# A change to a kernel

A Trainium2 kernel in raw Bass. Each change is traced through the code before it is run; then its result is given, and at the end why.

## The inputs

From the reference program:

~~~python
D_MODEL = 1024
BATCH = 1
SEQ = 2048
DEPTH = 2
DEC_BATCH = 8
DEC_SEQ = 4
PAST_LEN = 2048
PAGE_SIZE = 128
A_HEADS = 8
A_KV_HEADS = 2
A_GROUP = A_HEADS // A_KV_HEADS
A_HEAD_DIM = 64
WINDOW = 128
A_ROT_DIM = A_HEAD_DIM // 4
ROPE_THETA_A = 500000.0
B_HEADS = 4
B_DK = 128
B_DV = 128
RET_CHUNK = 128
ROPE_THETA_B = 10000.0
EPS = 1e-6
A_WIDTH = A_HEADS * A_HEAD_DIM
A_KV_WIDTH = A_KV_HEADS * A_HEAD_DIM
B_QK_WIDTH = B_HEADS * B_DK
B_V_WIDTH = B_HEADS * B_DV
MIX_WIDTH = A_WIDTH + B_V_WIDTH
SPLITS = (A_WIDTH, A_KV_WIDTH, A_KV_WIDTH, A_WIDTH, B_QK_WIDTH, B_QK_WIDTH, B_V_WIDTH, B_V_WIDTH)
IN_WIDTH = A_WIDTH + 2 * A_KV_WIDTH + A_WIDTH + 2 * B_QK_WIDTH + 2 * B_V_WIDTH
kernel_name = 'hymba_swa_sink_retention_step'
_drawn_inputs = setup_inputs
def setup_inputs(seed: int = 0) -> dict:
    key = jax.random.key(seed)
    ks = jax.random.split(key, 11)
    w_buf = min(WINDOW, PAST_LEN)
    f32 = jnp.float32
    return {
        'x_prompt': jax.random.normal(ks[0], (BATCH, SEQ, D_MODEL), f32),
        'x_sample': jax.random.normal(ks[1], (DEC_BATCH, DEC_SEQ, D_MODEL), f32),
        'cache_swa_k': jax.random.normal(ks[2], (DEPTH, DEC_BATCH, w_buf, A_KV_HEADS, A_HEAD_DIM), f32),
        'cache_swa_v': jax.random.normal(ks[3], (DEPTH, DEC_BATCH, w_buf, A_KV_HEADS, A_HEAD_DIM), f32),
        'state_ret': 0.5 * jax.random.normal(ks[4], (DEPTH, DEC_BATCH, B_HEADS, B_DK, B_DV), f32),
        'w_in': jax.random.normal(ks[5], (DEPTH, D_MODEL, IN_WIDTH), f32) * (D_MODEL ** -0.5),
        'w_out': jax.random.normal(ks[6], (DEPTH, MIX_WIDTH, D_MODEL), f32) * (MIX_WIDTH ** -0.5),
        'norm_g': 1.0 + 0.02 * jax.random.normal(ks[7], (DEPTH, D_MODEL), f32),
        'q_norm_g': 1.0 + 0.02 * jax.random.normal(ks[8], (DEPTH, A_HEAD_DIM), f32),
        'k_norm_g': 1.0 + 0.02 * jax.random.normal(ks[9], (DEPTH, A_HEAD_DIM), f32),
        'sinks': 0.5 * jax.random.normal(ks[10], (DEPTH, A_HEADS), f32),
    }
def setup_inputs(seed=0):
    import zlib
    import numpy as np
    out = dict(_drawn_inputs(seed))
    spreads = {}
    factors = {'q_norm_g': 8.0, 'sinks': 47.389}
    for name, (base, spread) in spreads.items():
        noise = np.random.default_rng([zlib.crc32(name.encode()), seed]).standard_normal(out[name].shape)
        drawn = base * np.exp(spread * noise) if base else spread * noise
        out[name] = jnp.asarray(drawn.astype(out[name].dtype))
    for name, factor in factors.items():
        out[name] = (out[name] * factor).astype(out[name].dtype)
    return out
~~~

## The kernel

This version passes the check below. Parts that the changes do not touch are left out, as marked.

~~~python
import concourse.bass as bass
from concourse import mybir
from contextlib import ExitStack
F32 = mybir.dt.float32
F16 = mybir.dt.float16
BF16 = mybir.dt.bfloat16
I32 = mybir.dt.int32
U16 = mybir.dt.uint16
ALU = mybir.AluOpType
ACT = mybir.ActivationFunctionType
AX = mybir.AxisListType
D_MODEL, SEQ, DEPTH, DEC_BATCH, DEC_SEQ, PAST = 1024, 2048, 2, 8, 4, 2048
# ... lines 13 to 20 left out
STEPS = TILES + 1
NS = DEC_BATCH * DEC_SEQ
ROWS = SEQ + NS
A_W, KV_W, B_W = A_HEADS * A_DIM, A_KV * A_DIM, B_HEADS * DK
# ... lines 25 to 106 left out
        self.sample = self.fixed and c == at
        self.first = self.fixed and c == (1 if at == 0 else 0)
# ... lines 109 to 111 left out
        self.c, self.i, self.at = c, i, at
# ... lines 113 to 118 left out
CV0 = 7
def mid(c, i=0):
    return Step(c, i, SAMPLE_AT)
# ... lines 122 to 130 left out
def early(c, i=0):
# ... lines 132 to 134 left out
def trunk(nc, x_prompt, x_sample, cache_k, cache_v, state_ret, w_in, w_out, norm_g, q_g, k_g, sinks,
          rope_ap, rope_as, rope_bp, rope_bs, mask_a, mask_s, decay, decay_s, cols, ident,
          y_p, y_s, nk_p, nv_p, nst_p, nk_s, nv_s, nst_s, mixed):
    with ExitStack() as ctx:
# ... lines 139 to 169 left out
        mq, mqq, minv, mdd = sb("mq", [P, 1]), sb("mqq", [P, 2]), sb("minv", [P, 2]), sb("mdd", [P, 2])
        xss, xms, xy, xt = (sb(n, [P, m]) for n, m in (("xss", 2), ("xms", 2), ("xy", 4), ("xt", 2)))
        ck = r1[:, 0:1024].rearrange("p (b c) -> p b c", c=KV_W)
        cv = r1[:, 1024:2048].rearrange("p (b c) -> p b c", c=KV_W)
# ... lines 174 to 209 left out
        pe_piece, act_piece, dve_piece = sem("pe_piece"), sem("act_piece"), sem("dve_piece")
# ... lines 211 to 213 left out
        a_qk, a_tk, a_te = sem("a_qk_ready"), sem("a_transposed"), sem("a_transposes_out")
# ... lines 215 to 225 left out
        ckv_ld, sts_ld = sem("cache_loaded"), sem("sample_state_loaded")
        mx_ld, x_ld = (sem("mixed_loaded0"), sem("mixed_loaded1")), (sem("x_loaded0"), sem("x_loaded1"))
        y_out = (sem("y_out0"), sem("y_out1"))
        o_sc, o_ms, o_tm, o_hi, o_lo = (sem(n) for n in (
            "o_scale", "o_scaled", "o_transposed", "o_hi", "o_lo"))
        h_sq, h_rs, h_xn, h_t, h_hi, h_lo = (sem(n) for n in (
# ... lines 232 to 236 left out
        ch_ou, ch_p, ch_h = sem("chain_o_unscale"), sem("chain_prologue"), sem("chain_h")
# ... lines 238 to 268 left out
        def piece(ph, L, s, p):
            if s.sample:
                return L * PIECES + PIECE0[ph] + 2 * s.at
            n = 3 if ph == "A" else 2
            if s.fixed and s.c < s.at:
                return L * PIECES + PIECE0[ph] + s.c * n + p
            return L * PIECES + PIECE0[ph] + 1 - n + s.v * n + p
# ... lines 276 to 295 left out
        def wparts(L, kind, k=KT, c=0):
# ... lines 297 to 328 left out
        def _(pe):
            def proj(ph, L, s, p, k0, k1):
# ... lines 331 to 333 left out
                if k0 == 0:
                    pe.wait_ge(dve_piece, j)
                    if ph == "O" and p == 0:
                        pe.wait_ge(o_lo, L * STEPS + s.v + 1)
                    if ph == "A" and p == 0:
                        pe.wait_ge(h_lo, L * STEPS + s.v + 1)
                for k in range(k0, k1):
                    for part, wpart in ((0, 0), (0, 1), (1, 0)):
                        if ph == "O":
# ... lines 343 to 351 left out
            def proj_sample(ph, L):
                s = Step(0) if ph == "A" else mid(SAMPLE_AT)
                j0 = piece(ph, L, s, 0)
                pe.wait_ge(dve_piece, j0 + 1 if ph == "A" else j0)
                if ph == "O":
                    pe.wait_ge(o_lo, L * STEPS + s.v + 1)
                if ph == "A":
                    pe.wait_ge(h_lo, L * STEPS + SAMPLE_AT + 1)
                for k in range(KT):
                    for part, wpart in ((0, 0), (0, 1), (1, 0)):
                        lhs = mT[s.par][:, k, part, 0:NS] if ph == "O" else hT[:, part, k, SEQ:SEQ + NS]
# ... lines 363 to 372 left out
            def a_T(L, s):
                if s.sample:
                    pe.wait_ge(a_qk, an(L, s) + 1)
                    alone(pe, ckv_ld, (L + 1) * 32)
                    pe.wait_ge(h_lo, (L + 1) * STEPS)
# ... lines 378 to 386 left out
                else:
                    if s.first:
                        pe.wait_ge(a_po, 2 * an(L, s))
                    pe.wait_ge(a_qk, an(L, s) + 1)
                    if not s.first:
# ... lines 392 to 397 left out
            def cached_keys(g):
                for q in range(DEC_BATCH):
                    last = nc.tensor.transpose(XX[q // 4][0:A_DIM, (q % 4) * P:(q % 4 + 1) * P],
                                               ck[:, q, g * A_DIM:(g + 1) * A_DIM], eye[:, :])
                return last
            def a_S(L, s, g):
# ... lines 404 to 429 left out
            def a_PT(L, s, g):
                if s.sample and g == 0:
                    pe.wait_ge(s_ce, L + 1)
                pe.wait_ge(a_ex, 2 * an(L, s) + g + 1)
                for q in range(8):
                    last = nc.tensor.transpose(XX[q // 4][:, (q % 4) * P:(q % 4 + 1) * P],
                                               prob[:, q * P:(q + 1) * P], eye[:, :])
                if s.sample:
                    last = nc.tensor.transpose(TK[0:NS, P:2 * P], prob[:, KEYS:KEYS + NS], eye[:, :])
                last.then_inc(a_pt, 1)
            def a_PV(L, s, g):
                n = an(L, s)
                if s.sample:
                    pe.wait_ge(a_po, 2 * n + g + 1)
                else:
                    pe.wait_ge(a_pl, 2 * tn(L, s) + g + 1)
                if not (s.sample and g == 0):
                    pe.wait_ge(a_mx, 2 * n + g)
                if s.sample:
                    for q in range(DEC_BATCH):
                        nc.tensor.matmul(OB[:, 0:A_DIM], pT[:, q * P:(q + 1) * P],
                                         cv[:, q, g * A_DIM:(g + 1) * A_DIM], start=(q == 0), stop=False)
                    o = A_W + KV_W + g * A_DIM
                    last = nc.tensor.matmul(OB[:, 0:A_DIM], pT[0:NS, KEYS:KEYS + P],
                                            land[0:NS, 0, o:o + A_DIM], start=False, stop=True)
                else:
                    for h in range(A_GROUP):
                        for q in range(2):
                            o = (h * 2 + q) * P
                            for e, ve in ((0, 0), (0, 1), (1, 0)):
                                last = nc.tensor.matmul(OB[:, h * A_DIM:(h + 1) * A_DIM], pT16[:, e, o:o + P],
                                                        v16[:, q, ve, h // 2 * A_DIM:(h // 2 + 1) * A_DIM],
                                                        start=(q == 0 and e == ve), stop=(q == 1 and e == 1))
                last.then_inc(a_pv, 1)
# ... lines 464 to 470 left out
            def b_ST(ph, L, s):
                r = s.rows
                if s.fixed and s.c == s.at + 1:
                    pe.wait_ge(b_su, bn(ph, L, s))
                pe.wait_ge(b_te, bn(ph, L, s) + 1)
                for h in range(2):
                    last = nc.tensor.matmul(S0[0:r, h * r:(h + 1) * r], qkT[:, (2 + h) * r:(3 + h) * r],
                                            qkT[:, h * r:(h + 1) * r], start=True, stop=True)
                last.then_inc(b_st, 1)
            def b_OS(ph, L, s):
# ... lines 481 to 483 left out
                if ph == "B0" and s.first:
# ... lines 485 to 491 left out
                for h in range(2):
                    v = land[0:r, b, 512 + h * P:512 + (h + 1) * P]
                    nc.tensor.matmul(OB[0:r, h * P:(h + 1) * P], stm[0:r, h * r:(h + 1) * r], v,
                                     start=True, stop=s.first)
# ... lines 496 to 499 left out
                    elif not s.first:
# ... lines 501 to 517 left out
            def o_Tm(L, s):
                if s.fixed and s.c == SAMPLE_AT + 1:
                    pe.wait_ge(o_lo, L * STEPS + s.v)
                alone(pe, o_ms, L * STEPS + s.v + 1)
                tr8(msc, m_banks(s), s.rows).then_inc(o_tm, 1)
            def h_T(L, s):
                n = hn(L, s)
                if not pro(L):
                    pe.wait_ge(h_lo, n)
                elif not (s.fixed and s.c < 2):
                    pe.wait_ge(h_lo, s.v - 1)
                alone(pe, h_xn, n + 1)
                tr8(xn_of(L, s), h_banks(L, s), s.rows).then_inc(h_t, 1)
            def step2(ph, L, s, f):
                for p in range(2):
                    for half in range(2):
                        proj(ph, L, s, p, half * KT // 2, (half + 1) * KT // 2)
                        for work in f[2 * p + half]:
                            work()
# ... lines 537 to 547 left out
                proj("A", L, s, 2, 3 * q, KT)
            def a_work(L, s, old=True):
                late = old and not (s - 2).sample
                def f0():
                    if old:
# ... lines 553 to 567 stand in the diff
                    a_S(L, s - 1, 1)
                return [f0, f1, f2, f3]
            def b_work(ph, L, s):
                return [[lambda: b_T(ph, L, s - 1)], [lambda: b_ST(ph, L, s - 1)],
                        [lambda: b_OS(ph, L, s - 1)], []]
# ... lines 573 to 579 left out
            def layer(L, last):
                E, F = Step(STEPS - 1), mid(STEPS - 1)
                T0, T1, S, T2 = (mid(c) for c in range(4))
                if not last:
                    pe.wait_ge(h_lo, (L + 1) * STEPS)
# ... lines 585 to 593 left out
                pe.wait_ge(w_lo, wparts(L, "B0"))
                step2("B0", L, T0, [
                    [lambda: a_PV(L, E - 1, 0), lambda: a_T(L, E), lambda: a_PT(L, E - 1, 1)],
                    [lambda: a_PV(L, E - 1, 1), lambda: a_S(L, E, 0)],
                    [],
# ... lines 599 to 606 stand in the diff
                        pe.wait_ge(w_lo, wparts(L, "B1"))
                        step2("B1", L, T0, b_work("B0", L, F + 1))
                        step2("B1", L, T1, b_work("B1", L, T1))
                    proj_sample(ph, L)
                    b_T(ph, L, T1)
                    step2(ph, L, T2, [
                        [lambda: b_ST(ph, L, T1)],
                        [lambda: b_OS(ph, L, T1), lambda: b_T(ph, L, S)],
                        [lambda: b_ST(ph, L, S)],
                        [lambda: b_OS(ph, L, S)]])
                    step2(ph, L, mid(4), b_work(ph, L, mid(4)))
                    with pe.Fori(0, (STEPS - 5) // 2 - hb(ph)) as i:
                        for c in (5, 6):
                            step2(ph, L, mid(c, i), b_work(ph, L, mid(c, i)))
                step2("B1", L, F - 1, b_work("B1", L, F - 1))
                step2("B1", L, F, [
                    [lambda: b_T("B1", L, F - 1)],
                    [lambda: b_ST("B1", L, F - 1), lambda: o_Tm(L, T0)],
                    [lambda: b_OS("B1", L, F - 1)],
                    [lambda: b_T("B1", L, F)]])
                pe.wait_ge(w_lo, wparts(L, "O"))
                step2("O", L, T0, [
                    [lambda: b_ST("B1", L, F), lambda: o_Tm(L, T1)],
                    [lambda: b_OS("B1", L, F)], [], []])
                def o_h(s):
                    return [] if last else [lambda: h_T(L, s)]
                def o_work(s):
# ... lines 634 to 641 stand in the diff
                step2("O", L, F - 1, o_work(F - 1))
                step2("O", L, F, o_work(F))
            with pe.Fori(0, DEPTH - 1) as L:
                layer(L, False)
            layer(DEPTH - 1, True)
        @block.vector
        def _(v):
# ... lines 649 to 664 left out
            def w_top(L, kind):
                n = 2 * wn(L, kind)
                v.wait_ge(ch_wm, n + 1)
                V.tensor_tensor(w_mx[:, :], w_mx[:, :], ones[:, :] if kind == "O" else g_cur[:, :],
# ... lines 669 to 676 left out
            def w_scale(L, kind):
# ... lines 678 to 681 left out
                V.tensor_scalar(w_gs[:, :], ones[:, :] if kind == "O" else g_cur[:, :], w_s[:, 0:1], None,
                                ALU.mult).then_inc(w_sc, 1)
                c = cs[kind]
                ch(V.tensor_scalar(c[:, 0:1], w_q[:, :], 1.0 if kind == "O" else 1.0 / H_SCALE, None, ALU.mult))
# ... lines 686 to 695 left out
            def w_gain(layer):
                src = g_all[:, layer, :] if isinstance(layer, int) else \
                    g_all[:, bass.ds(layer, 1), :].rearrange("p o k -> p (o k)")
                return V.tensor_copy(g_cur[:, :], src)
            def a_land_q(L, s):
# ... lines 701 to 707 left out
                if not s.sample:
                    last.then_inc(dve_piece, 1)
                V.tensor_reduce(ss[0:r, 0:8], sq[0:r, 0:A_W].rearrange("p (h d) -> p h d", d=A_DIM),
                                AX.X, ALU.add)
            def a_land_k(L, s):
# ... lines 713 to 721 left out
                if not s.sample:
                    last.then_inc(dve_piece, 1)
# ... lines 724 to 729 left out
            def a_rotate(L, s, ch):
# ... lines 731 to 733 left out
                tab = t_ras[0:r, :, :] if s.sample else (
                    t_rap[:, s.tile, :, :] if s.fixed else
                    t_rap[:, bass.ds(s.tile, 1), :, :].rearrange("p o c d -> p (o c) d"))
# ... lines 737 to 746 left out
                V.tensor_tensor(xb, rp1[0:r, :, 1, :], rp2[0:r, :, 0, :], ALU.add).then_inc(a_qk, 1)
# ... lines 748 to 754 left out
            def gate(ph, L, s, p, n, col):
# ... lines 756 to 762 left out
                V.scalar_tensor_tensor(out=th, in0=th, scalar=1.0, in1=src,
                                       op0=ALU.add, op1=ALU.mult).then_inc(dve_piece, 1)
# ... lines 765 to 783 left out
            def a_softmax(L, s, g):
# ... lines 785 to 799 left out
                else:
                    m = t_ma[:, 2 if s.first else s.par, :].bitcast(BF16)
# ... lines 802 to 845 left out
            def b_rope(ph, L, s):
                r, b = s.rows, lpar(ph, s)
                v.wait_ge(pe_piece, piece(ph, L, s, 0) + 1)
                tab = t_rbs[0:r, :, :] if s.sample else (
                    t_rbp[:, s.tile, :, :] if s.fixed else
                    t_rbp[:, bass.ds(s.tile, 1), :, :].rearrange("p o c d -> p (o c) d"))
# ... lines 852 to 862 left out
                else:
# ... lines 864 to 869 left out
                    last.then_inc(dve_piece, 1)
                    v.wait_ge(dve_piece, piece(ph, L, s, 0) + 2)
# ... lines 872 to 931 left out
            def o_scale(L, s):
                r, b = s.rows, s.par
                ch = Chain(v, ch_om, 2, L * STEPS + s.v)
                v.wait_ge(mx_ld[b], 16 * (L * (9 - b) + s.half + 1))
                ch(V.tensor_reduce(mq[0:r, :], mxt[0:r, b, :], AX.X, ALU.max, apply_absolute_value=True))
                ch(V.tensor_scalar(mqq[0:r, b:b + 1], mq[0:r, :], TOP, TINY, ALU.mult, ALU.max))
                V.reciprocal(minv[0:r, b:b + 1], mqq[0:r, b:b + 1]).then_inc(o_sc, 1)
                ch.end()
            def o_unscale(L, s):
                r, b = s.rows, s.par
                ch = Chain(v, ch_ou, 1, L * STEPS + s.v)
                ch(V.tensor_scalar(mdd[0:r, b:b + 1], mqq[0:r, b:b + 1], cs["O"][0:r, 0:1], None, ALU.mult))
                ch.end()
            def lo(ready, n, banks, r, dst):
                for q, bk in enumerate(banks):
                    v.wait_ge(ready, n + q + 1)
                    src = bk[:, :].rearrange("p (k t) -> p k t", t=P)[:, :, 0:r]
                    last = V.tensor_tensor(dst(1, q), src, dst(0, q), ALU.subtract)
                return last
            def o_mlo(L, s):
                m = mT[s.par]
                lo(o_hi, 2 * (L * STEPS + s.v), m_banks(s), s.rows,
                   lambda e, q: m[:, 4 * q:4 * q + 4, e, 0:s.rows]).then_inc(o_lo, 1)
            def h_lo_part(L, s):
                lo(h_hi, 2 * hn(L, s), h_banks(L, s), s.rows,
                   lambda e, q: hT[:, e, 4 * q:4 * q + 4, hcols(s)]).then_inc(h_lo, 1)
            def o_add(L, s, p):
                r, b = s.rows, s.par
                v.wait_ge(pe_piece, piece("O", L, s, p) + 1)
                if p == 0:
                    v.wait_ge(x_ld[b], 16 * (L * (9 - b) + s.half + 1))
                if s.sample:
                    for j in range(2 * p, 2 * p + 2):
                        x = xt_[0:r, b, j * 256:(j + 1) * 256]
                        last = V.scalar_tensor_tensor(out=x, in0=quarter("O", j)[:, 0:256], scalar=mdd[0:r, b:b + 1],
                                                      in1=x, op0=ALU.mult, op1=ALU.add)
                    if p == 1:
                        last.then_inc(dve_piece, 1)
                    return
                x = xt_[0:r, b, p * 512:(p + 1) * 512]
                V.scalar_tensor_tensor(out=x, in0=bank("O", s, p)[0:r, :], scalar=mdd[0:r, b:b + 1], in1=x,
                                       op0=ALU.mult, op1=ALU.add).then_inc(dve_piece, 1)
            def h_rstd(L, s):
                r, b = s.rows, s.par
                ch = Chain(v, ch_h, 1 + RSQRT_LINKS, L * STEPS + s.v)
                v.wait_ge(h_sq, hn(L, s) + 1)
                ch(V.tensor_scalar(xms[0:r, 0:1], xss[0:r, 0:1], 1.0 / D_MODEL, EPS, ALU.mult, ALU.add))
                y = xy[0:r, b:b + 1]
                rsqrt(ch, xms[0:r, 0:1], y, xt[0:r, 0:1])
                V.tensor_scalar(y, y, H_SCALE, None, ALU.mult).then_inc(h_rs, 1)
                ch.end()
# ... lines 983 to 991 left out
            E = Step(STEPS - 1)
            v.sem_inc(dve_piece, 1)
# ... lines 994 to 1004 left out
            for j in range(1, PAIRS + 1):
# ... lines 1006 to 1009 left out
                h_lo_part(-1, Step(2 * j - 2))
                h_lo_part(-1, Step(2 * j - 1))
# ... lines 1012 to 1020 left out
            h_lo_part(-1, E)
            v.wait_ge(c_ld, CONST_LOADS * 16)
            def layer(L, last):
                v.wait_ge(qk_ld, 32 * (L + 1))
                by_batch = sk_all[:, bass.ds(L, 1), :].rearrange("p o (g b h) -> p (o b) g h", g=A_KV, h=2)
# ... lines 1026 to 1028 left out
                V.tensor_copy(sks[:, :], sks_all[:, bass.ds(L, 1), :].rearrange("p o k -> p (o k)"))
                V.tensor_scalar(nsks[:, :], sks_all[:, bass.ds(L, 1), :].rearrange("p o k -> p (o k)"), -1.0,
# ... lines 1031 to 1066 left out
                for c in range(CV0):
# ... lines 1068 to 1075 left out
                with v.Fori(0, KT // 2) as i:
                    for c in (0, 1):
                        a_step(Step(CV0 + c, i), c + 2 * i)
                for c in range(CV0 + KT, STEPS):
                    a_step(Step(c))
                T0, T1, S, T2 = (mid(c) for c in range(4))
                F = mid(STEPS - 1)
                a_lo(L, E)
                a_plo(L, E - 1, 1)
                a_mix(L, E - 1, 1)
                a_vcopy(L, E)
                a_softmax(L, E, 0)
                V.memset(r1[:, 2048:2048 + 2 * 288], 0.0)
                b_rope("B0", L, T0)
                a_plo(L, E, 0)
                a_softmax(L, E, 1)
                gate("B0", L, T0, 1, 256, 768)
                a_mix(L, E, 0)
                b_rope("B0", L, T1)
                a_plo(L, E, 1)
                b_decay("B0", L, T0)
                a_mix(L, E, 1)
                gate("B0", L, T1, 1, 256, 768)
                b_state("B0", L, T0)
                b_mix("B0", L, T0)
                def b_step(ph, s, k=None):
                    nxt = "B1" if ph == "B0" else "O"
# ... lines 1103 to 1111 left out
                for ph, nxt in (("B0", "B1"), ("B1", "O")):
                    if ph == "B1":
                        b_decay("B0", L, F)
                        b_rope("B1", L, T0)
                        b_state("B0", L, F)
                        b_mix("B0", L, F)
                        gate("B1", L, T0, 1, 256, 768)
                        b_step("B1", T1)
                    b_rope(ph, L, S)
                    gate(ph, L, S, 1, 256, 768)
                    b_decay(ph, L, T1)
                    b_vbd(ph, L, S)
                    b_state(ph, L, T1)
                    b_mix(ph, L, T1)
                    b_decay(ph, L, S)
                    b_rope(ph, L, T2)
                    gate(ph, L, T2, 1, 256, 768)
                    for q in range(4):
                        w_absmax(L, nxt, q)
                    b_state(ph, L, S)
                    b_mix(ph, L, S)
                    for c in range(4, CV0):
                        b_step(ph, mid(c))
# ... lines 1135 to 1141 left out
                    with v.Fori(0, KT // 2) as i:
                        for c in (0, 1):
                            b_step(ph, mid(CV0 + c, i), c + 2 * i)
# ... lines 1145 to 1147 left out
                for s in (T0, T1):
                    o_scale(L, s)
                    o_unscale(L, s)
                b_decay("B1", L, F - 1)
                b_rope("B1", L, F)
                o_mlo(L, T0)
# ... lines 1154 to 1167 stand in the diff
                        v.wait_ge(dve_piece, piece("O", L, s - 1, 1) + 2)
                        o_unscale(L, s + 1)
                        o_mlo(L, s + 1)
                    if k is not None:
                        w_low(L + 1, "A", k, 0)
                    if not (s.fixed and s.c >= STEPS - 2):
                        o_scale(L, s + 2)
                    o_add(L, s, 0)
                    if k is not None:
                        w_low(L + 1, "A", k, 1)
                    if not last:
                        h_lo_part(L, s - 1)
                    o_add(L, s, 1)
                    if k is not None:
                        w_low(L + 1, "A", k, 2)
                o_step(T1)
                v.wait_ge(dve_piece, piece("O", L, T1, 1) + 2)
                o_unscale(L, T2)
                o_mlo(L, T2)
                if not last:
                    h_rstd(L, T1)
# ... lines 1189 to 1200 stand in the diff
                    if not last and c == 5:
                        w_top(L + 1, "A")
                    if not last and c == 6:
                        w_scale(L + 1, "A")
                with v.Fori(0, KT // 2) as i:
                    for c in (0, 1):
                        o_step(mid(CV0 + c, i), None if last else c + 2 * i)
                o_step(F - 1)
                o_step(F)
                if not last:
                    h_rstd(L, F)
                    h_lo_part(L, F)
# ... lines 1213 to 1216 left out
        def _(act):
            A = nc.scalar
            def w_high(L, kind, k, c):
                act.wait_ge(w_sc, wn(L, kind) + 1)
                done = wparts(L, kind, k, c)
                if not isinstance(done, int) or done > 0:
                    act.wait_ge(w_lo, done)
                A.activation(w16(kind, k, c, 0), raw(kind, k, c), ACT.Copy,
                             scale=w_gs[:, run(k, 1)]).then_inc(w_hi, 1)
# ... lines 1226 to 1231 stand in the diff
                r, b, c = s.rows, s.par, cs["A"]
                act.wait_ge(pe_piece, piece("A", L, s, 1) + 1)
                if s.fixed and s.c == 2:
                    act.wait_ge(kvs_out, (L + 1) * 256)
# ... lines 1236 to 1242 left out
            def a_tanh(L, s):
                r = s.rows
                act.wait_ge(pe_piece, piece("A", L, s, 2) + 1)
                src, c = (quarter("A", 2), cs["A"][2 * NS:3 * NS, :]) if s.sample else (bank("A", s, 2), cs["A"])
                A.activation(land[0:r, s.par, A_W + 2 * KV_W:], src[0:r, :], ACT.Tanh,
                             scale=c[0:r, 1:2]).then_inc(act_piece, 1)
            def a_tout(L, s):
                act.wait_ge(a_tk, an(L, s) + 1)
                if s.sample:
                    A.activation(qT[0:A_DIM, 0:A_HEADS * NS], TK[0:A_DIM, 0:A_HEADS * NS], ACT.Copy)
                    A.activation(knew[0:A_DIM, :, :].rearrange("p g n -> p (g n)"),
                                 TK[0:A_DIM, A_HEADS * NS:(A_HEADS + A_KV) * NS], ACT.Copy)
                    last = cached_keys_out()
                else:
                    A.activation(kT_hi[:, s.par, :], S0[:, 0:P], ACT.Copy, scale=qk_s[:, 1:2])
                    A.activation(qT16[:, 0, :], TK[:, :], ACT.Copy, scale=qk_s[:, 0:1]).then_inc(qk_hi, 1)
                    return
                last.then_inc(a_te, 1)
# ... lines 1261 to 1287 left out
            def b_vg(ph, L, s):
                r, b, c = s.rows, lpar(ph, s), cs[ph]
                act.wait_ge(pe_piece, piece(ph, L, s, 1) + 1)
# ... lines 1291 to 1326 left out
            def o_mscale(L, s):
                r, b, n = s.rows, s.par, L * STEPS + s.v
                act.wait_ge(o_sc, n + 1)
                if not s.sample:
                    act.wait_ge(o_tm, n)
                A.activation(msc[0:r, :], mxt[0:r, b, :], ACT.Copy, scale=minv[0:r, b:b + 1]).then_inc(o_ms, 1)
            def hi(banks, r, dst, ready):
                for q, bk in enumerate(banks):
                    src = bk[:, :].rearrange("p (k t) -> p k t", t=P)[:, :, 0:r]
                    A.activation(dst(q), src, ACT.Copy).then_inc(ready, 1)
            def o_mhi(L, s):
                act.wait_ge(o_tm, L * STEPS + s.v + 1)
                m = mT[s.par]
                hi(m_banks(s), s.rows, lambda q: m[:, 4 * q:4 * q + 4, 0, 0:s.rows], o_hi)
            def h_squares(L, s):
                r = s.rows
                if pro(L):
                    act.wait_ge(x4_ld[s.ring], 16 * (s.turn + 1))
                    x, out, col = x4[0:r, s.ring, :], xsq, 0 if s.par or s.sample else 1
                    if not s.sample:
                        act.wait_ge(h_sq, s.v)
                else:
                    act.wait_ge(dve_piece, piece("O", L, s, 1) + 2)
                    x, out, col = xt_[0:r, s.par, :], xn, 0
                    act.wait_ge(h_t, hn(L, s))
                A.activation(out[0:r, :], x, ACT.Square, accum_out=xss[0:r, col:col + 1]).then_inc(h_sq, 1)
            def h_norm(L, s):
                r, col = s.rows, s.par
                x = xt_[0:r, s.par, :]
                if pro(L):
                    x, col = x4[0:r, s.ring, :], 0 if s.sample else (2, 3, 0, 1)[(s.c - 1) % 4]
                    if not (s.fixed and s.c < 2):
                        act.wait_ge(h_t, s.v - 1)
                act.wait_ge(h_rs, hn(L, s) + 1)
                A.activation(xn_of(L, s)[0:r, :], x, ACT.Copy, scale=xy[0:r, col:col + 1]).then_inc(h_xn, 1)
            def h_hi_part(L, s):
                act.wait_ge(h_t, hn(L, s) + 1)
                hi(h_banks(L, s), s.rows, lambda q: hT[:, 0, 4 * q:4 * q + 4, hcols(s)], h_hi)
            E = Step(STEPS - 1)
            act.wait_ge(init, 1)
            h_squares(-1, early(0))
            h_norm(-1, early(0))
            h_squares(-1, early(1))
            h_squares(-1, early(2))
            for j in range(1, TILES // 2 + 1):
                h_norm(-1, early(2 * j - 1))
                if j < TILES // 2:
                    h_squares(-1, early(2 * j + 1))
                    h_squares(-1, early(2 * j + 2))
                h_hi_part(-1, early(2 * j - 2))
                h_norm(-1, early(2 * j))
                h_hi_part(-1, early(2 * j - 1))
# ... lines 1379 to 1381 left out
                            w_high(0, "A", q, c)
            h_hi_part(-1, E)
            def layer(L, last):
                def a_step(s, k=None):
                    tail, old = not s.sample, not (s.fixed and s.c < 2)
# ... lines 1387 to 1397 stand in the diff
                    if tail:
                        a_exp(L, s - 1, 0)
                        if (s - 1).sample:
                            act.wait_ge(s_ct, L + 1)
                            cached_keys_out().then_inc(s_ce, 1)
# ... lines 1403 to 1405 left out
                    if tail:
                        a_exp(L, s - 1, 1)
                    a_tanh(L, s)
                for c in range(CV0):
                    a_step(Step(c))
                with act.Fori(0, KT // 2) as i:
                    for c in (0, 1):
                        a_step(Step(CV0 + c, i), c + 2 * i)
                for c in range(CV0 + KT, STEPS):
                    a_step(Step(c))
                a_tout(L, E)
                a_pout(L, E - 1, 1)
                a_exp(L, E, 0)
                a_pout(L, E, 0)
                T0, T1, S, T2 = (mid(c) for c in range(4))
                F = mid(STEPS - 1)
                b_vg("B0", L, T0)
                a_exp(L, E, 1)
                b_tout("B0", L, T0)
                a_pout(L, E, 1)
                b_vg("B0", L, T1)
                b_squares("B0", L, T0)
                def b_step(ph, s, k=None):
                    nxt = "B1" if ph == "B0" else "O"
# ... lines 1430 to 1436 left out
                for ph in ("B0", "B1"):
                    if ph == "B1":
                        b_tout("B0", L, F)
                        b_squares("B0", L, F)
                        b_vg("B1", L, T0)
                        b_step("B1", T1)
                    act.wait_ge(b_mx, bn(ph, L, T0) + 1)
                    b_vg(ph, L, S)
                    b_tout(ph, L, T1)
                    b_squares(ph, L, T1)
                    b_tout(ph, L, S)
                    act.wait_ge(b_mx, bn(ph, L, T1) + 1)
                    b_vg(ph, L, T2)
                    b_squares(ph, L, S)
                    for c in range(4, CV0):
                        b_step(ph, mid(c))
                    with act.Fori(0, KT // 2) as i:
                        for c in (0, 1):
                            b_step(ph, mid(CV0 + c, i), c + 2 * i)
# ... lines 1456 to 1458 left out
                o_mscale(L, T0)
                b_tout("B1", L, F - 1)
                o_mhi(L, T0)
                o_mscale(L, T1)
# ... lines 1463 to 1466 left out
                o_mhi(L, T1)
                o_mscale(L, S)
                if not last:
                    act.wait_ge(st_out, (L + 1) * 64 + 64)
                def o_step(s, k=None):
                    if not last:
                        h_squares(L, s - 1)
                    if not (s.fixed and s.c == STEPS - 1):
                        o_mhi(L, s + 1)
                    if k is not None:
                        w_high(L + 1, "A", k, 0)
                    if not last:
                        h_norm(L, s - 1)
                    if not (s.fixed and s.c >= STEPS - 2):
                        o_mscale(L, s + 2)
                    if k is not None:
                        w_high(L + 1, "A", k, 1)
                    if not last:
                        h_hi_part(L, s - 1)
                    if k is not None:
                        w_high(L + 1, "A", k, 2)
                o_step(T1)
                o_mhi(L, T2)
                if not last:
# ... lines 1491 to 1499 stand in the diff
                        o_step(mid(CV0 + c, i), None if last else c + 2 * i)
                o_step(F - 1)
                o_step(F)
                if not last:
                    h_squares(L, F)
                    h_norm(L, F)
                    h_hi_part(L, F)
# ... lines 1507 to 1510 left out
        def _(pool):
            G = nc.gpsimd
            def share_max(L, kind):
                alone(pool, w_max, wn(L, kind) + 1)
                G.partition_all_reduce(w_am[:, :], w_m1[:, :], P, bass.bass_isa.ReduceOp.max).then_inc(w_all, 1)
# ... lines 1516 to 1520 left out
            def layer(L, last):
                for kind, after in (("B0", "A"), ("B1", "B0"), ("O", "B1"), ("A", "O"))[:3 if last else 4]:
                    nl = L + 1 if kind == "A" else L
                    pool.wait_ge(dve_piece, L * PIECES + PIECE0[after] + 1)
# ... lines 1525 to 1530 left out
        def _(sp):
            def xs(s, prompt, sample):
                return sample if s.sample else (
                    prompt[s.col:s.col + P, :] if s.fixed else prompt[bass.ds(s.col, P), :])
            def load_x(L, s, prompt, sample):
                sp.dma_start(xt_[0:s.rows, s.par, :], xs(s, prompt, sample)).then_inc(x_ld[s.par], 16)
            def mixed_rows(s):
                return slice(s.col, s.col + s.rows) if s.fixed else bass.ds(s.col, P)
# ... lines 1539 to 1547 left out
            def load_mixed(L, s):
                p = s.par
                if s.fixed and s.c <= SAMPLE_AT:
                    for c in (1, 2):
                        sp.wait_ge(mix_out[c % 2], 16 * mix_count("B1", L, mid(c)) + 16)
                else:
                    sp.wait_ge(mix_out[p], 16 * mix_count("B1", L, s) + 16)
                    sp.wait_ge(mix_out[1 - p], 16 * (L * MIX_OUT[1 - p] + MIX_OUT0["B1"][1 - p]) + 16)
                sp.dma_start(mxt[0:s.rows, p, :], mixed[mixed_rows(s), :]).then_inc(mx_ld[p], 16)
            def load_states(ph, L):
                for h in range(2):
                    src = state_ret[bass.ds(L, 1), :, 2 * hb(ph) + h, :, :].rearrange("o b k v -> k (o b) v")
# ... lines 1560 to 1564 left out
            def load_gains(layer):
                one = slice(layer, layer + 1) if isinstance(layer, int) else bass.ds(layer, 1)
# ... lines 1567 to 1572 left out
            for c in range(4):
                load_early(early(c))
# ... lines 1575 to 1577 left out
            for c in range(4, 8):
                next_early(early(c))
# ... lines 1580 to 1589 left out
            with nc.allow_non_contiguous_dma(reason="small gains and sinks"):
                load_gains(0)
                each = -(-len(loads) // (STEPS - 8))
                for c in range(8, STEPS):
                    next_early(early(c))
                    for dst, src in loads[(c - 8) * each:(c - 7) * each]:
                        sp.dma_start(dst, src).then_inc(c_ld, 16)
            sp.dma_start(ys, xp).then_inc(xy_cp, 16)
            sp.dma_start(ysm, xsm).then_inc(xy_cp, 16)
            for o, i in ((nk_s, cache_k), (nv_s, cache_v)):
# ... lines 1600 to 1612 stand in the diff
                        sp.dma_start(o[bass.ds(L, 1), q, WINDOW - DEC_SEQ:WINDOW].rearrange("o w g d -> (o w) (g d)"),
                                     land[q * DEC_SEQ:(q + 1) * DEC_SEQ, 0, c0:c0 + KV_W]).then_inc(kvs_out, 16)
                store_mix("A", L, Step(0))
                load_states("B0", L)
                store_mix("A", L, Step(1))
# ... lines 1618 to 1620 left out
                        store_mix("A", L, Step(c, i))
                for o, c0 in ((nk_p, A_W), (nv_p, A_W + KV_W)):
                    sp.dma_start(at(o).rearrange("o n w g d -> (o n w) (g d)"),
                                 land[:, E.par, c0:c0 + KV_W]).then_inc(kv_out, 16)
                if not last:
# ... lines 1626 to 1631 stand in the diff
                    for h in range(2):
                        sp.wait_ge(b_su, bn(ph, L, S) + 1)
                        dst = at(nst_s)[:, :, 2 * hb(ph) + h, :, :].rearrange("o b k v -> k (o b) v")
                        sp.dma_start(dst, stS[:, h, :, :]).then_inc(sts_out, 16)
                    store_mix(ph, L, S)
# ... lines 1637 to 1639 left out
                    else:
                        load_mixed(L, T0)
                        load_mixed(L, T1)
                        sp.wait_ge(xy_cp, 32)
                        load_x(L, T0, ys, ysm)
# ... lines 1645 to 1650 stand in the diff
                        load_x(L, T1, ys, ysm)
                    sp.wait_ge(b_su, bn(ph, L, F) + 1)
                    for h in range(2):
# ... lines 1654 to 1662 stand in the diff
                    sp.wait_ge(dve_piece, piece("O", L, s, 1) + 2)
                    sp.dma_start(xs(s, ys, ysm), xt_[0:s.rows, s.par, :]).then_inc(y_out[s.par], 16)
                    if loads:
                        alone(sp, y_out[s.par], 16 * (L * (9 - s.par) + s.half + 1))
# ... lines 1667 to 1673 stand in the diff
                    for c in (3, 4):
# ... lines 1675 to 1680 stand in the diff
                alone(sp, y_out[1], 16 * (L + 1) * 8)
            with sp.Fori(0, DEPTH - 1) as L:
                layer(L, False)
            layer(DEPTH - 1, True)
# ... lines 1685 to 1689 left out
            for p in range(2):
                sp.wait_ge(y_out[p], 16 * DEPTH * (9 - p))
# ... lines 1692 to 1719 left out
~~~

## The check

Each version is built for the chip and then run in the instruction-level simulator with its race detector on. The run must end, and the outputs must be finite and agree with the reference within bounds. A version can fail by a data race, a semaphore race, a deadlock, NaN or inf, wrong values, a read of memory that it has not written, or a refusal by the build. The simulator fills memory that was never written with NaN and refuses most reads of bytes that still belong to an earlier tile. The race detector takes semaphore waits and drains, with what follows from them, as order. Queue order serves between TensorE's matmuls and transposes, except in the row-tile case below; on another engine it does not order a compute instruction's write after an earlier compute instruction's read, whatever the distance. It also counts as data races, when nothing orders them, two engines on one PSUM bank and 32-partition quadrant, reads included; two matmuls from different row tiles of one tiling mode into one bank and quadrant; and two Pool instructions in which different Q7 cores both read or both write the same 16 partitions, the cores being counted from each operand's start partition. A wait on an engine's compute instruction covers its earlier compute instructions. Most reads of SBUF or PSUM bytes last written under another tensor's name are refused, padding included.

## Change 1, to the kernel above

~~~diff
--- before.py
+++ after.py
@@ -553,15 +553,20 @@
                         a_PV(L, s - 2, 0)
                     if old and not late:
                         a_PT(L, s - 2, 1)
-                    a_T(L, s - 1)
+                    if not (s - 1).sample:
+                        a_T(L, s - 1)
                     if late:
                         a_PT(L, s - 2, 1)
                 def f1():
-                    a_S(L, s - 1, 0)
+                    if (s - 1).sample:
+                        a_T(L, s - 1)
+                    else:
+                        a_S(L, s - 1, 0)
                 def f2():
                     if old:
                         a_PV(L, s - 2, 1)
                     if (s - 1).sample:
+                        a_S(L, s - 1, 0)
                         cached_keys(1).then_inc(s_ct, 1)
                 def f3():
                     a_PT(L, s - 1, 0)
@@ -599,8 +604,8 @@
                     [lambda: a_PT(L, E, 0), lambda: a_S(L, E, 1)]])
                 step2("B0", L, T1, [
                     [lambda: a_PV(L, E, 0), lambda: b_T("B0", L, T0)],
-                    [lambda: a_PT(L, E, 1), lambda: b_ST("B0", L, T0)],
-                    [lambda: a_PV(L, E, 1)],
+                    [lambda: a_PT(L, E, 1)],
+                    [lambda: b_ST("B0", L, T0), lambda: a_PV(L, E, 1)],
                     [lambda: b_OS("B0", L, T0)]])
                 for ph in ("B0", "B1"):
                     if ph == "B1":
@@ -634,8 +639,8 @@
                     return [[] if s.fixed and s.c == STEPS - 1 else [lambda: o_Tm(L, s + 1)], [], o_h(s - 1), []]
                 step2("O", L, T1, [[lambda: o_Tm(L, S)], [], o_h(T0), [lambda: o_Tm(L, T2)]])
                 proj_sample("O", L)
-                step2("O", L, T2, [[lambda: o_Tm(L, mid(4))], o_h(T1), o_h(S), []])
-                step2("O", L, mid(4), o_work(mid(4)))
+                step2("O", L, T2, [[lambda: o_Tm(L, mid(4))], o_h(T1), [], []])
+                step2("O", L, mid(4), [[lambda: o_Tm(L, mid(5))] + o_h(S), [], o_h(T2), []])
                 with pe.Fori(0, (STEPS - 7) // 2) as i:
                     for c in (5, 6):
                         step2("O", L, mid(c, i), o_work(mid(c, i)))
@@ -1154,14 +1159,16 @@
                 b_state("B1", L, F - 1)
                 b_mix("B1", L, F - 1)
                 gate("B1", L, F, 1, 256, 768)
+                o_scale(L, S)
                 b_decay("B1", L, F)
                 o_add(L, T0, 0)
                 b_state("B1", L, F)
                 o_mlo(L, T1)
                 b_mix("B1", L, F)
                 o_add(L, T0, 1)
-                o_scale(L, S)
-                def o_step(s, k=None):
+                def o_step(s, k=None, early=False):
+                    if early and not last:
+                        h_lo_part(L, s - 2)
                     if not last:
                         h_rstd(L, s - 1)
                     if not (s.fixed and s.c == STEPS - 1):
@@ -1189,12 +1196,20 @@
                 o_scale(L, mid(4))
                 o_add(L, S, 0)
                 o_add(L, S, 1)
+                o_unscale(L, mid(4))
+                o_mlo(L, mid(4))
                 if not last:
                     h_lo_part(L, T1)
+                    h_rstd(L, S)
+                o_scale(L, mid(5))
+                o_add(L, T2, 0)
+                o_add(L, T2, 1)
+                if not last:
                     w_gain(L + 1).then_inc(ch_l, 1)
                     v.wait_ge(ch_l, L * 2 + 3)
                 for c in range(3, CV0):
-                    o_step(mid(c))
+                    if c > 3:
+                        o_step(mid(c), early=c == 4)
                     if not last and c < 6:
                         for q in ((0, 1), (2, 3, 4), (5, 6, 7))[c - 3]:
                             w_absmax(L + 1, "A", q)
@@ -1226,6 +1241,8 @@
             def a_q(L, s):
                 r = s.rows
                 act.wait_ge(pe_piece, piece("A", L, s, 0) + 1)
+                if s.first:
+                    act.wait_ge(a_qk, L * STEPS + 1)
                 A.activation(sq[0:r, 0:A_W], bank("A", s, 0)[0:r, :], ACT.Square,
                              scale=cs["A"][0:r, 0:1]).then_inc(act_piece, 1)
             def a_kv(L, s):
@@ -1387,11 +1404,13 @@
                     late = old and not (s - 2).sample
                     if old and not late:
                         a_pout(L, s - 2, 1)
-                    if tail:
+                    if tail and not (s - 1).sample:
                         a_tout(L, s - 1)
                     if late:
                         a_pout(L, s - 2, 1)
                     a_q(L, s)
+                    if tail and (s - 1).sample:
+                        a_tout(L, s - 1)
                     if k is not None:
                         w_high(L, "B0", k, 0)
                     a_kv(L, s)
@@ -1491,9 +1510,21 @@
                     h_squares(L, T1)
                     h_norm(L, T1)
                 o_mscale(L, mid(4))
+                o_mhi(L, mid(4))
                 if not last:
                     h_hi_part(L, T1)
-                for c in range(3, CV0):
+                    h_squares(L, S)
+                    h_norm(L, S)
+                o_mscale(L, mid(5))
+                o_mhi(L, mid(5))
+                if not last:
+                    h_hi_part(L, S)
+                    h_squares(L, T2)
+                    h_norm(L, T2)
+                o_mscale(L, mid(6))
+                if not last:
+                    h_hi_part(L, T2)
+                for c in range(5, CV0):
                     o_step(mid(c))
                 with act.Fori(0, KT // 2) as i:
                     for c in (0, 1):
@@ -1600,13 +1631,15 @@
                 for l in range(DEPTH):
                     sp.dma_start(o[l, :, 0:WINDOW - DEC_SEQ].rearrange("b w g d -> b (w g d)"),
                                  i[l, :, DEC_SEQ:WINDOW].rearrange("b w g d -> b (w g d)")).then_inc(kc_out, 16)
+            def load_caches(L):
+                for dst, src in ((ck, cache_k), (cv, cache_v)):
+                    sp.dma_start(dst, src[bass.ds(L, 1)].rearrange("o b w g d -> w (o b) (g d)")).then_inc(ckv_ld, 16)
+            sp.wait_ge(h_lo, STEPS)
+            load_caches(0)
             E = Step(STEPS - 1)
             def layer(L, last):
                 def at(x):
                     return x[bass.ds(L, 1)]
-                sp.wait_ge(h_lo, (L + 1) * STEPS)
-                for dst, src in ((ck, cache_k), (cv, cache_v)):
-                    sp.dma_start(dst, at(src).rearrange("o b w g d -> w (o b) (g d)")).then_inc(ckv_ld, 16)
                 sp.wait_ge(a_qk, L * STEPS + 1)
                 for o, c0 in ((nk_s, A_W), (nv_s, A_W + KV_W)):
                     for q in range(DEC_BATCH):
@@ -1626,6 +1659,9 @@
                     load_gains(L + 1)
                 T0, T1, S, T2 = (mid(c) for c in range(4))
                 F = mid(STEPS - 1)
+                def next_mixed(s):
+                    sp.wait_ge(o_ms, L * STEPS + s.v + 1)
+                    load_mixed(L, s + 2)
                 for ph in ("B0", "B1"):
                     store_mix(ph, L, T0)
                     store_mix(ph, L, T1)
@@ -1645,6 +1681,8 @@
                     with sp.Fori(0, (STEPS - 5) // 2) as i:
                         for c in (3, 4):
                             store_mix(ph, L, mid(c, i))
+                    if ph == "B1":
+                        next_mixed(T0)
                     store_mix(ph, L, F - 1)
                     if ph == "B1":
                         sp.wait_ge(b_qk, (L + 1) * 2 * STEPS)
@@ -1654,9 +1692,6 @@
                         sp.dma_start(at(nst_p)[:, 0, 2 * hb(ph) + h, :, :].rearrange("o k v -> (o k) v"),
                                      state[:, h * P:(h + 1) * P]).then_inc(st_out, 16)
                     store_mix(ph, L, F)
-                def next_mixed(s):
-                    sp.wait_ge(o_ms, L * STEPS + s.v + 1)
-                    load_mixed(L, s + 2)
                 def o_step(s, loads=True, mixed_loads=True):
                     if mixed_loads:
                         next_mixed(s + 1)
@@ -1667,7 +1702,6 @@
                         if not last:
                             sp.wait_ge(h_xn, hn(L, s) + 1)
                         load_x(L, s + 2, ys, ysm)
-                next_mixed(T0)
                 for c in range(3):
                     o_step(mid(c))
                 with sp.Fori(0, (STEPS - 7) // 2) as i:
@@ -1675,6 +1709,9 @@
                         o_step(mid(c, i))
                 o_step(F - 3)
                 o_step(F - 2, mixed_loads=False)
+                if not last:
+                    sp.wait_ge(o_ms, (L + 1) * STEPS)
+                    load_caches(L + 1)
                 o_step(F - 1, False, False)
                 o_step(F, False, False)
                 alone(sp, y_out[0], 16 * (L + 1) * 9)
~~~

### Trace

1. The hunks, in order.
 - PE `a_work`: for the sample step, `a_T` moves from f0 to f1 and `a_S(.,0)` from f1 to f2 (TK, XX, S0; `a_tk`, `s_ct`).
 - PE B0/T1: `b_ST` moves from f1 to f2 (S0, `b_st`).
 - PE O: `h_T(S)` moves from T2's step to `mid(4)`'s f0. `o_Tm(mid(5))` stays in that f0.
 - DVE: `o_scale(L, S)` moves ahead of `b_decay("B1", L, F)` (`mq`, `mqq`, `minv`, `mx_ld`). `o_step` gains `early`.
 - DVE: `o_step(mid(3))` is unrolled by hand into `o_unscale(mid(4))`, `o_mlo(mid(4))`, `h_rstd(S)`, `o_scale(mid(5))` and two `o_add(T2)` (`mdd`, `mT`, `minv`, `xt_`).
 - ACT: `a_q` on the first step gains a wait on `a_qk`. The sample's `a_tout` follows `a_q`.
 - ACT O: steps 3 and 4 are unrolled.
 - SP: cache loads move to before the layer and to late O. `next_mixed(T0)` moves into B1.

2. `a_T(sample)` in f1. The step is `Step(1)`, so `old` is false and f0 is empty. Could ACT's `a_q(Step(1))`, now ahead of `a_tout(sample)`, overwrite `sq` while DVE still reads the sample's squares? The added wait is `a_qk >= L*STEPS+1`. That is the increment on the last rotate instruction for `Step(0)`, and it covers earlier DVE instructions. `a_kv` still follows `a_tout`, as before. That closes `sq`. The DVE `a_step` body is left out, so its order against the later `a_S(sample,0)` is not visible. ACT still runs `a_exp(s - 1, 0)` after `a_kv`, and `cached_keys(1)` still follows `a_S` in f2.

3. `b_ST` in f2. Does PE reach f2 before it needs anything from `b_decay(T0)`? T1's p1 waits until T0's p1 has been consumed. DVE issues `gate(T0)` before `a_plo(E,1)` and `b_decay(T0)`. `a_PV(E,1)` needs `a_plo(E,1)`, which also precedes `b_decay`. There is no cycle.

4. Early `o_scale(S)`. It writes `minv[:,0]` and `mqq[:,0]`, which served T0. Could ACT still be reading `minv[:,0]` in `o_mscale(T0)`? `o_scale` first waits on `mx_ld[0]`. SP issues that load only after `sp.wait_ge(o_ms, L * STEPS + s.v + 1)` for T0. The load now sits before `store_mix(F-1)`. ACT's `o_mscale(T0)` precedes `b_tout(F-1)`, and DVE's `o_scale(T0)` precedes `b_mix(F-1)`, so nothing needs the delayed store. `mdd[:,0]` is not written here. This closes.

5. The unrolled DVE part. Before the change, `o_step(mid(3))` ran
 `v.wait_ge(dve_piece, piece("O", L, s - 1, 1) + 2)` and then `o_unscale(L, s + 1)`. With s = 3 the wait names S's only piece and the unscale is for `mid(4)`. After the change the text is
 `o_add(L, S, 0)`, `o_add(L, S, 1)`, `o_unscale(L, mid(4))`.
 What bytes meet? `o_add(S, p)` passes `scalar=mdd[0:r, b:b + 1]` with b = `S.par`. `o_unscale` writes `mdd[0:r, b:b + 1]` with b = `mid(4).par`. The counts `9 - b` give parity 0 nine steps and parity 1 eight, so parity alternates over 17 visits. S is visit 2 and `mid(4)` is visit 4, so both use column 0. Rows are 0:32 against 0:128, so rows 0:32 of column 0 are read and then written.

6. Does anything inside `o_unscale` order the write after the read? Its body is printed whole: a `Chain` on `ch_ou`, one `tensor_scalar`, then `ch.end()`. It has no wait on `dve_piece`. `ch_ou` is incremented by unscales only, not by `o_add`. The `Chain` class is left out. The printed code puts an explicit `dve_piece` wait ahead of `o_unscale(L, T2)` and of the one in `o_step`, for exactly this reuse of `mdd`. `o_add(S, 1)` increments `dve_piece` on its last instruction, but DVE does not wait for that value before the write. `o_scale(mid(4))` and its `mx_ld` wait come before the adds, so they order nothing after them. The check says that queue order on DVE does not order a write after an earlier read. The pair is unordered in both layers on every schedule.

7. `o_unscale(mid(5))` in `o_step(mid(4))`. Its wait names T2's piece 1, and T2 and `mid(5)` share column 1, so that one is guarded. Only the `mid(4)` write lost its guard, because `if c > 3` skips the `mid(3)` call.

8. O ordering for a hang. ACT runs `o_mhi(4)`, hi T1, squares and norm S, `o_mscale(5)`, `o_mhi(5)`, hi S, squares and norm T2, `o_mscale(6)`, hi T2. `o_mhi(5)` needs `o_Tm(5)` in f0 of step 4, after a half projection that needs `o_mlo(4)` and `o_add(T2,0)`. DVE issues both before `h_lo_part(S)`. `h_T(T2)` waits for `h_lo` of S, which the `early` call supplies. `h_T` keeps its order T0, T1, S, T2, 4. No cycle.

9. Cache loads. `load_caches(0)` keeps the `h_lo >= STEPS` wait. `load_caches(L+1)` waits for `o_ms >= (L+1)*STEPS`, so every `o_mscale` of the layer has read `mxt`. F's scale is issued in step F-2, and its mixed load in SP's `o_step(F - 3)`, both earlier, so SP does not stall for ever. PE's `ckv_ld` wait is (L+1)*32, and PE consumed the previous 32 before O began. The full layout of `r1` is left out.

10. Weighing. The other moves close on printed waits, apart from left-out layout lines. The write of `mdd[:,0]` by `o_unscale(L, mid(4))` right behind the reads in `o_add(L, S, ...)` has lost its `dve_piece` wait, whatever the timing. The values would probably still be right, since the reads come earlier in the queue, but the detector should report a write after a read with nothing ordering them. The forecast is a data race.

Verdict before the run: it fails with a data race (chance of passing: 5 in 100).

### Result

The version failed with a data race.

~~~text
RaceCondition: Single-core race (core 0)
WRITE(mdd) without proper synchronization with prior op READ(mdd) which is DVE instruction #2405, but this WRITE is only synchronized with DVE instructions through #2400.
Prior Instruction I-10737 : DVE TensorScalarPtr out=[dt.float32@r1_set+2816:[[4096, 32], [1, 256]]] in=[dt.float32@PB_set+49152:[[512, 32], [1, 256]], dt.float32@mdd_set:[[2, 32], [1, 1]], dt.float32@r1_set+2816:[[4096, 32], [1, 256]]] op0=AluOpType.mult reverse0=False op1=AluOpType.add reverse1=False apply_transpose=False is_tensor_scalar_addr=False is_scalar_tensor_tensor=True is_tensor_tensor_scan=False negate_second_output=False  update:S[dve_piece]++1
Current Instruction I-10738 : DVE TensorScalarPtr out=[dt.float32@mdd_set:[[2, 128], [1, 1]]] in=[dt.float32@mqq_set:[[2, 128], [1, 1]], dt.float32@cs_O_set:[[8, 128], [1, 1]]] op0=AluOpType.mult reverse0=False op1=AluOpType.bypass reverse1=False apply_transpose=False is_tensor_scalar_addr=False is_scalar_tensor_tensor=False is_tensor_tensor_scan=False negate_second_output=False  update:S[chain_o_unscale]++1
~~~

## Trying a fix

Steps 5 and 6 found this fault. `I-10737`, DVE #2405, is the last quarter of `o_add(L, S, 1)`, reading `mdd` column 0 on 32 rows; `I-10738` is `o_unscale(L, mid(4))` writing 128 rows, ordered only through #2400. The lost `dve_piece` wait must return.

~~~diff
--- before.py
+++ after.py
@@ -1197,4 +1197,5 @@
                 o_add(L, S, 0)
                 o_add(L, S, 1)
+                v.wait_ge(dve_piece, piece("O", L, S, 1) + 2)
                 o_unscale(L, mid(4))
                 o_mlo(L, mid(4))
~~~

The wait counts the increment on S's last `o_add`, which covers its earlier reads of `mdd`. That increment is already queued on DVE, so the wait cannot hang, and the count is the one `o_step(mid(3))` used. `o_unscale(L, mid(5))` keeps its own wait. What remains is a second fault hidden later: the reordered PE and ACT work in O, or `load_caches(L + 1)` into `r1`, whose full layout is left out. Passing is likely. Chance of passing: 82 in 100.

The patched version failed with a data race.

~~~text
RaceCondition: Single-core race (core 0)
WRITE(r1) without proper synchronization with prior op READ(r1) that updates y_out1 to 128, but this WRITE only waited on y_out1 >= 112. The prior op is SDMA packets on HWDGE queue of SP (qSPDynamicHW) engines 0,1,2,3,4,5,6,7,8,9,10,11,12,13,14,15 (#191 on engine 0).
Prior Instruction I-17869 :  SP DMACopy wait:S[dve_piece]>=147 out=[dt.float32@out_0_set+1835008:[[1024, 128], [1, 1024]]] in=[dt.float32@r1_set+3072:[[4096, 128], [1, 1024]]] queue=qSPDynamicHW mode=Copy oob_is_err=True cce_op=AluOpType.bypass single_packet=False ant_dge_precooked=True  update:S[y_out1]+=16
Current Instruction I-16343 : ACT Activation out=[dt.float32@r1_set+3072:[[4096, 64], [1, 64]]] in=[dt.float32@TK_set+256:[[512, 64], [1, 64]], 0, 1, 0] func=ActivationFunctionType.Copy 
~~~

### A second try, on top of the first

The first fault is gone; one it hid now shows. `I-17869` is SP's last parity-1 store, of `F - 1`, in layer 0 (1835008 / 1024 = row 1792), reading `r1` until `y_out1` is 128. `I-16343` is the `knew` copy in layer 1's `a_tout` of the sample, known ordered only to 112. Before, `load_caches` came after `alone(sp, y_out[1], 16 * (L + 1) * 8)`, so PE's `ckv_ld` wait carried that order to ACT through `a_tk`. The change loads the caches before the stores of `F - 1` and `F`, and the order is lost. PE must wait for the stores itself in `a_T`; that keeps the early load. `F` on `y_out[0]` lost its order likewise, so both counts are waited for.

~~~diff
--- before.py
+++ after.py
@@ -375,4 +375,6 @@
                     pe.wait_ge(a_qk, an(L, s) + 1)
                     alone(pe, ckv_ld, (L + 1) * 32)
+                    pe.wait_ge(y_out[0], 16 * L * 9)
+                    pe.wait_ge(y_out[1], 16 * L * 8)
                     pe.wait_ge(h_lo, (L + 1) * STEPS)
                     for g in range(A_KV):
~~~

In layer 1 the counts are 144 and 128, all of layer 0's stores; in layer 0 they are zero. `a_tk` passes the order to ACT and onward. The stores need nothing from PE's next layer, so no cycle arises, and later increments follow through `dve_piece`. The risk is a use of `r1` in layer 1 that does not come after `a_T`; its layout is left out. Such a use would likely have raced before the change too, so passing is likely. Chance of passing: 82 in 100.

The patched version passed the check.

The run confirms both waits together: the `mdd` and `r1` races are gone; it was not run on a chip. The patch cures the faults and keeps the early cache loads, but holds PE's sample transposes until layer 0's stores finish. The `y_out[0]` wait, on unprinted layout, was not tested alone. "PE must wait for the stores itself" is too strong: an ACT wait before the copies in `a_tout` would order the reported write as well.

## Why change 1 failed

The rule for the first race comes from the check: queue order on DVE does not order a write after an earlier read. In the passing kernel `o_step(mid(3))` ran `v.wait_ge(dve_piece, piece("O", L, s - 1, 1) + 2)` before its unscale, and with s = mid(3) that wait covered S's last piece.

The second race follows from the same check: only waits, drains and what follows from them order ACT's write after a DMA's read. In the passing kernel both `alone` waits on `y_out` came before the next layer's cache loads on SP, and that order reached ACT through the loads. A load moved ahead of those waits no longer carries them.

The Trainium skill (VectorE: DVE Perf Modes) reports stale same-engine reads after writes, which is the opposite direction of the `mdd` pair. Neither race was tried on a chip.

The trace in hindsight. The forecast was right. Steps 5 and 6 decided the first race, and they hold. Step 9 missed that the moved cache loads no longer follow the `y_out` waits, so the statement in step 10 that "The other moves close on printed waits" does not hold for that move; the run of the first try showed the second race there. Only that statement's reservation, "apart from left-out layout lines", leaves room for it, since the lines that put `knew` on bytes of `xt_` are not printed. Steps 2, 3, 4 and 9 rested partly on left-out lines: the DVE `a_step` body, the PE's `j`, the chain waits and the `r1` layout. Step 6 inferred from the name and the printed uses that `ch_ou` does not cover the adds, since the `Chain` body is left out; the first message settles that doubt. The patched version still has the step orders that step 8 found free of a cycle, and its run ended.

To carry over. When a loop step is written out by hand, list every wait in its old body and check that each reappears before the same write, or that another wait or drain orders the same pair. When a DMA is moved ahead of waits on its queue, list what those waits ordered for other engines. Here the first slip lost the guard of a per-parity scalar column, and the second lost the order of the next layer's writes after the last stores.
